# A change to a kernel

A Trainium2 kernel in raw Bass for eight cores. Each change is traced through the code before it is run; then its result is given, and at the end why.

## The inputs

From the reference program:

~~~python
D_MODEL = 1024
BATCH = 8
SEQ = 2048
DEPTH = 2
DEC_BATCH = 128
DEC_SEQ = 1
PAST_LEN = 16384
N_EVEN = (DEPTH + 1) // 2
N_ODD = DEPTH // 2
EPS = 1e-6
MEM_LEN = 256
X_HEADS = 4
X_HEAD_DIM = D_MODEL // X_HEADS
D_A = D_MODEL // 2
CONV_A_W = 31
D_B = D_MODEL // 2
POOL_WINDOWS = (2, 4, 8, 16)
MAX_POOL = 16
POOL_GROUP_DIM = D_B // len(POOL_WINDOWS)
D_C = D_MODEL // 2
C_HEADS = 4
C_HEAD_DIM = D_C // C_HEADS
CHUNK = 128
D_D = D_MODEL // 2
CONV_D_W = 3
D_FF = ((8 * D_MODEL + 3 * 256 - 1) // (3 * 256)) * 256
def setup_inputs(seed: int = 0) -> dict:
    key = jax.random.key(seed)
    ks = iter(jax.random.split(key, 40))
    f_in_even = 2 * D_A + D_B
    f_in_odd = 2 * D_C + 3 * D_D
    return {
        'x_prompt': _nrm(next(ks), (BATCH, SEQ, D_MODEL), 1.0),
        'x_sample': _nrm(next(ks), (DEC_BATCH, DEC_SEQ, D_MODEL), 1.0),
        'mem_prompt': _nrm(next(ks), (BATCH, MEM_LEN, D_MODEL), 1.0),
        'state_convA': _nrm(next(ks), (N_EVEN, DEC_BATCH, CONV_A_W - 1, D_A), 0.5),
        'state_poolB': _nrm(next(ks), (N_EVEN, DEC_BATCH, MAX_POOL - 1, D_B), 1.0),
        'state_convD': _nrm(next(ks), (N_ODD, DEC_BATCH, CONV_D_W - 1, D_D), 0.5),
        'cache_mem_k': _nrm(next(ks), (DEPTH, DEC_BATCH, MEM_LEN, X_HEADS, X_HEAD_DIM), 1.0),
        'cache_mem_v': _nrm(next(ks), (DEPTH, DEC_BATCH, MEM_LEN, X_HEADS, X_HEAD_DIM), 1.0),
        'norm_mix': 1.0 + _nrm(next(ks), (DEPTH, D_MODEL), 0.01),
        'norm_x': 1.0 + _nrm(next(ks), (DEPTH, D_MODEL), 0.01),
        'norm_ffn': 1.0 + _nrm(next(ks), (DEPTH, D_MODEL), 0.01),
        'norm_final': 1.0 + _nrm(next(ks), (D_MODEL,), 0.01),
        'w_in_even': _nrm(next(ks), (N_EVEN, D_MODEL, f_in_even), D_MODEL ** -0.5),
        'conv_a_w': _nrm(next(ks), (N_EVEN, CONV_A_W, D_A), CONV_A_W ** -0.5),
        'conv_a_b': _nrm(next(ks), (N_EVEN, D_A), 0.01),
        'ln_a_g': 1.0 + _nrm(next(ks), (N_EVEN, D_A), 0.01),
        'ln_a_b': _nrm(next(ks), (N_EVEN, D_A), 0.01),
        'pool_b_w': _nrm(next(ks), (N_EVEN, len(POOL_WINDOWS), POOL_GROUP_DIM, POOL_GROUP_DIM), POOL_GROUP_DIM ** -0.5),
        'pool_b_scale': 1.0 + _nrm(next(ks), (N_EVEN, D_B), 0.1),
        'w_out_even': _nrm(next(ks), (N_EVEN, D_A + D_B, D_MODEL), (D_A + D_B) ** -0.5),
        'w_in_odd': _nrm(next(ks), (N_ODD, D_MODEL, f_in_odd), D_MODEL ** -0.5),
        'ln_c_g': 1.0 + _nrm(next(ks), (N_ODD, D_C), 0.01),
        'ln_c_b': _nrm(next(ks), (N_ODD, D_C), 0.01),
        'ws_c': _nrm(next(ks), (N_ODD, C_HEADS, CHUNK, CHUNK), CHUNK ** -0.5),
        'bs_c': 1.0 + _nrm(next(ks), (N_ODD, C_HEADS, CHUNK), 0.01),
        'conv_d_w': _nrm(next(ks), (N_ODD, CONV_D_W, D_D), CONV_D_W ** -0.5),
        'w_out_odd': _nrm(next(ks), (N_ODD, D_C + D_D, D_MODEL), (D_C + D_D) ** -0.5),
        'wq_x': _nrm(next(ks), (DEPTH, D_MODEL, D_MODEL), D_MODEL ** -0.5),
        'wk_x': _nrm(next(ks), (DEPTH, D_MODEL, D_MODEL), D_MODEL ** -0.5),
        'wv_x': _nrm(next(ks), (DEPTH, D_MODEL, D_MODEL), D_MODEL ** -0.5),
        'wo_x': _nrm(next(ks), (DEPTH, D_MODEL, D_MODEL), D_MODEL ** -0.5),
        'w_gate': _nrm(next(ks), (DEPTH, D_MODEL, D_FF), D_MODEL ** -0.5),
        'w_up': _nrm(next(ks), (DEPTH, D_MODEL, D_FF), D_MODEL ** -0.5),
        'w_down': _nrm(next(ks), (DEPTH, D_FF, D_MODEL), D_FF ** -0.5),
    }
~~~

## The kernel

This version passes the check below. Parts that the changes do not touch are left out, as marked.

~~~python
import numpy as np
import concourse.bass as bass
import concourse.mybir as mybir
from concourse.bass_utils import run_bass_kernel_spmd
from contextlib import ExitStack
F32 = mybir.dt.float32
BF16 = mybir.dt.bfloat16
I32 = mybir.dt.int32
ALU = mybir.AluOpType
AF = mybir.ActivationFunctionType
AX = mybir.AxisListType
NCORE = 8
D = 1024
SEQ = 2048
NS = 16
DFF = 2816
EPS = 1e-6
S = "s"
PT4 = (0, 1, 2, 3)
# ... lines 20 to 23 left out
UNITS = [(g, f, n) for g, us in enumerate(FFN) for f, n in us]
LAST = len(UNITS) - 1
F_LAST = range(UNITS[LAST][1], UNITS[LAST][1] + UNITS[LAST][2])
# ... lines 27 to 30 left out
KVH = [(0, 0), (0, 1), (1, 0), (1, 1)]
# ... lines 32 to 50 left out
        self.before = {}
        self.after = {}
# ... lines 53 to 59 left out
    def tick(self, kind, key, by=1, frees=None):
        self.n[kind] += by
        self.value[kind, key] = self.n[kind]
        if frees is not None:
            self.after.setdefault(frees, {})[kind] = self.n[kind]
        return self.sem.get(kind), by
    def land(self, kind, key):
        return self.tick(kind, key, 16)
    def bank(self, key, hold=False):
        while self.turn % 8 in self.held:
            self.turn += 1
        b = self.turn % 8
        self.turn += 1
        if hold:
            self.held.add(b)
        self.bank_of[key] = b
        self.before[key] = self.last[b]
        self.last[b] = key
        return b
# ... lines 79 to 87 left out
    def wait_ge(self, kind, key):
        self.wait_value(kind, self.t.value[kind, key] if self.e.real else self.t.value.get((kind, key), 1))
# ... lines 90 to 93 left out
    def bank(self, key, hold=False):
        b = self.t.bank(key, hold)
        for kind, v in self.t.freed(key):
            self.wait_value(kind, v)
        return b
class Dry:
    real = False
    def then_inc(self, sem, by):
        return self
    def wait_ge(self, sem, v):
        return self
# ... lines 105 to 123 left out
def build_program():
# ... lines 125 to 146 left out
    with ExitStack() as es:
        T = Table()
        def sbt(name, shape, dt):
            return es.enter_context(nc.sbuf_tensor(name, list(shape), dt))
        xT = [sbt("xT%d" % t, [128, 8, 512], F32) for t in PT4]
        xS = sbt("xS", [128, 8, NS], F32)
# ... lines 153 to 156 left out
        ident_f = sbt("ident_f", [128, 128], F32)
# ... lines 158 to 162 left out
        eps_t = sbt("eps_t", [128, 1], F32)
# ... lines 164 to 188 left out
        smv = [sbt("smv%d" % i, [128, 16], F32) for i in range(2)]
        slots = sbt("slots", [128, 12288], F32)
        WW = 11640
        W = sbt("W", [128, WW], F32)
        pb = [es.enter_context(nc.psum_tensor("pb%d" % i, [128, 512], F32)) for i in range(8)]
# ... lines 194 to 209 left out
        def bk(key):
            return pb[T.bank_of[key]]
# ... lines 212 to 245 left out
        sta = ktw[0:120, 0:1024].rearrange("p (j f) -> p j f", f=256)
        wrep = vpw[0:120, 0:256]
# ... lines 248 to 289 left out
        gF = av(W, 30720, [128, D], F32)
        ys = [av(W, 35008, [128, D], F32), av(W, 39104, [128, D], F32), av(hA, 0, [128, D], F32), av(hA, 4096, [128, D], F32)]
        def hbuf(n, t):
            return hT[t] if n[:3] == "ffn" else hT[t % 2]
# ... lines 294 to 299 left out
        def x_ready(n, t):
            if n == "mix0":
                return "a_x", t
            o = {"x0": "m0", "ffn0": "a0", "x1": "m1", "ffn1": "a1"}.get(n)
            if o is not None:
                return "v_add", (o, t)
            return "v_add", ("d", 0, 3, t)
# ... lines 307 to 397 left out
        def sp_hist(p, hf):
            cols = slice(256 * hf, 256 * hf + 256)
# ... lines 400 to 409 left out
        def y_buf(t, s):
            return 0 if t == S else (1 + 4 * t + s) % 4
        def y_steps():
            return [(S, 0)] + [(t, s) for t in PT4 for s in range(4)]
# ... lines 414 to 488 left out
        def pool_kvw(p, h):
            i, hf = KVH[h]
# ... lines 491 to 682 left out
        def pe_x(p, t, blocks):
            e = p.e
            for s in blocks:
                i = xbuf(t, s)
                p.wait_ge(xsem(t, s), (t, s if t > 1 else 3))
                for kq in range(2):
                    b = p.bank(("x", t, s, kq))
                    for k4 in range(4):
                        kc = kq * 4 + k4
# ... lines 692 to 877 left out
        def pe_attn(p, l, mixer_out):
            e = p.e
            sample = pe_attn_sample(p, l)
# ... lines 881 to 892 left out
            def transposed(t, s):
                for i in range(2):
                    T.drop(("s", l, t, s, i))
                p.wait_ge("v_pn", (l, t, s))
                b = p.bank(("pt", l, t, s))
                for h in range(4):
                    for mc in range(2):
                        j = h * 2 + mc
                        i = e.transpose(out=bf(b)[:, j * 128:(j + 1) * 128], in_=Pn[s % 2][:, h, mc * 128:(mc + 1) * 128], identity=ident_b[:])
                i.then_inc(*T.tick("m_pt", (l, t, s)))
# ... lines 903 to 917 left out
            for t in PT4:
                scores(t, 0)
                scores(t, 1)
                if t == 0:
                    p.wait_ge("v_h", ("x%d" % l, S))
                    proj_sample(p, ("qs", l), [lambda kc, f0=f0: Wq[:, kc, f0:f0 + 128] for f0 in range(0, 1024, 128)]).then_inc(*T.tick("m_q", (l, S)))
# ... lines 924 to 928 left out
                next(sample, None)
                transposed(t, 1)
                scores(t, 3)
                filler(t, 2)
# ... lines 933 to 941 stand in the diff
                filler(t, 4)
                next(sample, None)
# ... lines 944 to 951 left out
                if 0 < t < 3:
                    pe_rms(p, "ffn%d" % l, t - 1)
                next(sample, None)
            pe_gu(p, l, 1, 1)
            next(sample, None)
# ... lines 957 to 965 stand in the diff
                pass
            pe_out_sample(p, "a%d" % l, Wo, oS)
            pe_down(p, l, 0, 0, (0, 4))
            pe_rms(p, "ffn%d" % l, S)
            pe_down(p, l, 0, 0, (4, 8))
# ... lines 971 to 1033 left out
        def pe_gu(p, l, f, t):
            u = unit_of(f)
            q = f - UNITS[u][1]
            p.wait_ge("d_gu%d" % (u % 2), (l, u, 1))
            p.wait_ge("v_h", ("ffn%d" % l, t))
            for j, kind in enumerate("gu"):
                proj(p, (kind, l, f, t), lambda kc: gu[u % 2][j][:, kc, q * 128:(q + 1) * 128], hT[t]).then_inc(*T.tick("m_" + kind, (l, f, t)))
# ... lines 1041 to 1045 left out
        def pe_down(p, l, g, t, part=(0, 8), half=None):
            n = g_len(g)
            p.wait_ge("d_dn%d" % (g % 2), (l, g))
            p.wait_ge("v_act", (l, g_first(g) + n - 1, t))
            if t == S:
                b = p.bank(("ds", l, g))
                for oc in range(8):
                    i = group(p, pb[b][:, oc * NS:(oc + 1) * NS], [(dn[g % 2][:, j, oc * 128:(oc + 1) * 128], actS[:, j, :]) for j in range(n)])
                i.then_inc(*T.tick("m_d", (l, g, S)))
                return
            for oc in range(*part):
                tk = slice(0, 512) if half is None else slice(256 * half, 256 * half + 256)
                b = p.bank(("d", l, g, t, oc, half))
                group(p, pb[b][:, tk], [(dn[g % 2][:, j, oc * 128:(oc + 1) * 128], act[:, j, t, tk]) for j in range(n)]).then_inc(*T.tick("m_d", (l, g, t, oc, half)))
                T.tick("m_d", (l, g, t, oc), 0)
        def pe_ffn(p, l):
            side = pe_side(p) if l == 0 else iter(())
            for u in range(2, len(UNITS)):
# ... lines 1064 to 1080 left out
                pe_down(p, l, g, S)
                pe_down(p, l, g, 1)
                pe_rms(p, "mix1", 0)
                pe_down(p, l, g, 2)
                pe_rms(p, "mix1", S)
                pe_rms(p, "mix1", 1)
                pe_down(p, l, g, 3)
# ... lines 1088 to 1116 stand in the diff
        def pe_v(p, t):
            h = hT[t % 2]
            p.wait_ge("v_h", ("mix1", t))
            for s in range(4):
                b = p.bank(("v", t, s))
                group(p, pb[b][:, :], [(h[:, kc, s * 128:(s + 1) * 128], WC[:, kc, 512:1024]) for kc in range(8)]).then_inc(*T.tick("m_v", (t, s)))
        def pe_u(p, t):
            for c in range(4):
                proj(p, ("u", "o", t, c), lambda kc: WC[:, kc, c * 128:(c + 1) * 128], hT[t % 2]).then_inc(*T.tick("m_oddu", (t, c)))
        def pe_chb(p, t):
            for c in range(4):
                p.wait_ge("d_od%d" % (c // 2), 2)
                for k, i in (("c", 1), ("h", 2), ("b", 0)):
                    proj(p, ("od", t, c, k), lambda kc: WD[c // 2][:, kc, i, (c % 2) * 128:(c % 2) * 128 + 128], hT[t % 2]).then_inc(*T.tick("m_odd", (t, c, k)))
        def pe_chb_sample(p):
            proj_sample(p, "chbs", [lambda kc, i=i, c=c: WD[c // 2][:, kc, i, (c % 2) * 128:(c % 2) * 128 + 128] for i in (1, 2, 0) for c in range(4)]).then_inc(
# ... lines 1133 to 1142 left out
        def act_prog(p):
# ... lines 1144 to 1158 left out
            act_rstd(p, "mix0", 0)
            p.wait_ge("m_x", S)
            e.activation(out=xS[:], in_=bk(("x", S))[:, 0:8 * NS].rearrange("p (a t) -> p a t", t=NS), func=AF.Copy).then_inc(*T.tick("a_x", S, frees=("x", S)))
            act_sq(p, "mix0", S)
# ... lines 1163 to 1173 stand in the diff
            act_in(p, 1)
            act_kv(p, 0)
            act_kv(p, 1)
            for t in (1, 2):
                act_x(p, t + 1, (0, 1))
                act_x(p, t + 1, (2, 3))
                act_sq(p, "mix0", t + 1)
# ... lines 1181 to 1202 left out
            for g in range(4):
                i = e.activation(out=yS[:, 4 + g, :], in_=bk("pools")[:, g * NS:(g + 1) * NS], func=AF.Identity, scale=prm[:, C_PBS + g:C_PBS + g + 1])
            i.then_inc(*T.tick("a_pooly", S, frees="pools"))
            act_q(p, 0, 0, 0, 3)
            act_sq(p, "x0", S)
            act_ln(p, 3)
# ... lines 1209 to 1214 stand in the diff
            act_uv_sample(p)
            act_v(p, 0)
# ... lines 1217 to 1233 left out
            act_sq(p, "x1", 1)
            act_rstd(p, "x1", 1)
# ... lines 1236 to 1238 left out
        def act_x(p, t, blocks):
            if t == 3:
# ... lines 1241 to 1257 stand in the diff
                    p.wait_ge("v_h", (p.norm_s, S))
                p.e.activation(out=hS[:], in_=xS[:], func=AF.Square).then_inc(*T.tick("a_sq", (n, S)))
                return
# ... lines 1261 to 1274 stand in the diff
            p.wait_ge("m_rms", (n, t))
            if t == S:
                p.norm_s = n
            elif rstd_of(n, t) is rstd2:
# ... lines 1279 to 1284 left out
            else:
                if p.norm is not None:
                    p.wait_ge("v_h", p.norm)
                p.norm = (n, t)
            p.e.activation(out=r, in_=b[:, 0:NS] if t == S else b[:, :], func=AF.Ln, bias=eps_t[:, 0:1], scale=1.0).then_inc(*T.tick("a_ln", (n, t), frees=("rms", n, t)))
            p.wait_ge("a_ln", (n, t))
            p.e.activation(out=r, in_=r, func=AF.Exp, scale=-0.5).then_inc(*T.tick("a_rstd", (n, t)))
        def act_kv(p, h):
            i, hf = KVH[h]
            for mc in range(2):
# ... lines 1295 to 1299 left out
                p.e.dma_start(out=(o_pk, o_pv)[i][0, mc * 128:(mc + 1) * 128, hf * 512:(hf + 1) * 512], in_=stg[mc]).then_inc(*T.land("d_stg%d" % mc, (h, mc)))
# ... lines 1301 to 1321 left out
        def act_in(p, t):
            e = p.e
            for c in range(4):
# ... lines 1325 to 1328 left out
                p.wait_ge("m_even", (t, c, "z"))
                p.wait_ge("v_zh", (t, "in"))
# ... lines 1331 to 1337 stand in the diff
            p.wait_ge("m_even", S)
            p.e.activation(out=aS[2][:], in_=b[:, 64:128].rearrange("p (c t) -> p c t", t=NS), func=AF.Sigmoid).then_inc(*T.tick("a_sig", S))
            p.e.activation(out=aS[0][:], in_=b[:, 128:192].rearrange("p (c t) -> p c t", t=NS), func=AF.Copy).then_inc(*T.tick("a_zb", S, frees="evs"))
        def act_conv(p, t):
            e = p.e
            for c in range(4):
# ... lines 1344 to 1347 left out
                bias = prm[:, C_AB + c:C_AB + c + 1]
                e.activation(out=ca[:, c, :], in_=b[:, :], func=AF.Identity, bias=bias, scale=1.0).then_inc(*T.tick("a_cab", (t, c, "f"), frees=("conv", t, c)))
                e.activation(out=yTe[:, c, :], in_=b[:, :], func=AF.Identity, bias=bias, scale=1.0).then_inc(*T.tick("a_cab", (t, c), frees=("conv", t, c)))
                e.activation(out=csq[:, c, :], in_=b[:, :], func=AF.Square, bias=bias, scale=1.0).then_inc(*T.tick("a_csq", (t, c), frees=("conv", t, c)))
        def act_pooly(p, t):
            for g in range(4):
                p.wait_ge("m_pool", (t, g))
                p.e.activation(out=yTe[:, 4 + g, :], in_=bk(("pool", t, g))[:, :], func=AF.Identity, scale=prm[:, C_PBS + g:C_PBS + g + 1]).then_inc(
                    *T.tick("a_pooly", (t, g), frees=("pool", t, g)))
        def act_ln(p, t):
# ... lines 1358 to 1362 left out
            e.activation(out=tmp1, in_=b[:, :], func=AF.Square).then_inc(*T.tick("a_lnt", (t, "m2")))
            e.activation(out=tmp2, in_=b[:, :], func=AF.Copy).then_inc(*T.tick("a_lnt", (t, "mu"), frees=("lnm", t)))
            p.wait_ge("v_lnt", t)
            e.activation(out=tmp1, in_=tmp1, func=AF.Ln, bias=eps_t[:, 0:1], scale=1.0).then_inc(*T.tick("a_lnt", (t, "ln")))
            p.wait_ge("a_lnt", (t, "ln"))
            e.activation(out=tmp1, in_=tmp1, func=AF.Exp, scale=-0.5).then_inc(*T.tick("a_lnt", (t, "rs")))
        def act_lny(p, t):
            for c in range(4):
                p.wait_ge("v_lny", (t, c))
                p.e.activation(out=yTe[:, c, :], in_=ca[:, c, :], func=AF.Silu, scale=prm[:, C_LAG + c:C_LAG + c + 1], bias=prm[:, C_LAB + c:C_LAB + c + 1]).then_inc(
                    *T.tick("a_lny", (t, c)))
# ... lines 1374 to 1390 left out
        def act_tok(p, key, stage, nrow, after=None):
# ... lines 1392 to 1395 left out
        def act_q(p, l, t, lo, hi):
            for fc in range(lo, hi):
                p.wait_ge("m_q", (l, t, fc))
                if l and t == 0 and fc == 0:
                    p.wait_ge("v_yg", (3, 3))
                p.e.activation(out=qT[:, fc, :], in_=bk(("q", l, t, fc))[:, :], func=AF.Identity, scale=0.0625).then_inc(*T.tick("a_q", (l, t, fc), frees=("q", l, t, fc)))
        def act_attn(p, l):
            e = p.e
            sample = act_attn_sample(p, l)
            def probs(t, s):
# ... lines 1406 to 1414 left out
                for h in range(4):
                    e.activation(out=Pun[r][:, h, :], in_=bk(("s", l, t, s, h // 2))[:, (h % 2) * 256:(h % 2) * 256 + 256], func=AF.Exp,
                                 bias=sm2[r][:, h:h + 1], scale=1.0, accum_out=sm2[r][:, 4 + h:5 + h]).then_inc(*T.tick("a_p", (l, t, s, h), frees=("s", l, t, s, h // 2)))
            def transposed(t, s):
                p.wait_ge("m_pt", (l, t, s))
                e.activation(out=PT[:, :, s * 128:(s + 1) * 128], in_=bf(T.bank_of["pt", l, t, s]).rearrange("p (a t) -> p a t", t=128), func=AF.Copy).then_inc(
                    *T.tick("a_pt", (l, t, s), frees=("pt", l, t, s)))
            def filler(t, part):
                if part >= 2:
                    if t < 3:
# ... lines 1425 to 1431 stand in the diff
                    p.wait_ge("m_q", (l, S))
                    e.activation(out=qS[:], in_=bk(("qs", l))[:, 0:8 * NS].rearrange("p (a t) -> p a t", t=NS), func=AF.Identity, scale=0.0625).then_inc(
                        *T.tick("a_q", (l, S), frees=("qs", l)))
                probs(t, 1)
# ... lines 1436 to 1459 stand in the diff
                if 0 < t < 3:
                    act_rstd(p, "ffn%d" % l, t - 1)
                next(sample, None)
            act_silu(p, l, 1, 1)
# ... lines 1464 to 1473 stand in the diff
                pass
            act_sq(p, "ffn%d" % l, S)
            act_rstd(p, "ffn%d" % l, S)
            for u in range(2):
                act_silu_sample(p, l, u)
        def act_attn_sample(p, l):
# ... lines 1480 to 1491 left out
            e.activation(out=S_sm, in_=bk(("ss", l))[:, 0:256], func=AF.Exp, bias=sms[:, 0:1], scale=1.0, accum_out=sms[:, 4:5]).then_inc(
# ... lines 1493 to 1506 left out
        def act_silu(p, l, f, t):
            if (f, t) == (0, 0):
                p.silus = 0
                p.before = []
            if len(p.before) >= 2:
                p.wait_ge("v_act", p.before[-2])
            p.wait_ge("m_g", (l, f, t))
            p.e.activation(out=silu_buf(p), in_=bk(("g", l, f, t))[:, :], func=AF.Silu).then_inc(*T.tick("a_silu", (l, f, t), frees=("g", l, f, t)))
            p.before.append((l, f, t))
# ... lines 1516 to 1521 left out
        def act_ffn(p, l):
            side = act_side(p) if l == 0 else iter(())
            for u in range(2, len(UNITS)):
# ... lines 1525 to 1534 left out
                if u % 2 == 0 or g < 3:
                    continue
                act_sq(p, "mix1", 0)
                act_rstd(p, "mix1", 0)
                act_sq(p, "mix1", S)
                act_sq(p, "mix1", 1)
                act_rstd(p, "mix1", S)
# ... lines 1542 to 1586 stand in the diff
            p.e.activation(out=aS[0][:], in_=b[:, 0:64].rearrange("p (c t) -> p c t", t=NS), func=AF.Copy).then_inc(*T.tick("a_vs", "u"))
            p.e.activation(out=aS[1][:], in_=b[:, 64:128].rearrange("p (c t) -> p c t", t=NS), func=AF.Copy).then_inc(*T.tick("a_vs", "v", frees="uvs"))
        def act_v(p, t):
            for s in range(4):
                m = smv[s % 2]
                p.wait_ge("v_vst", (t, s))
                p.e.activation(out=m[:, 10:11], in_=m[:, 9:10], func=AF.Ln, bias=eps_t[:, 0:1], scale=1.0).then_inc(*T.tick("a_vr", (t, s, "ln")))
                p.wait_ge("a_vr", (t, s, "ln"))
                p.e.activation(out=m[:, 10:11], in_=m[:, 10:11], func=AF.Exp, scale=-0.5).then_inc(*T.tick("a_vr", (t, s)))
# ... lines 1596 to 1607 left out
        def dve_prog(p):
            e = p.e
            p.wait_ge("p_const", "ident")
            e.tensor_copy(out=ident_b[:], in_=ident_f[:]).then_inc(*T.tick("v_const", "id"))
            e.tensor_tensor(out=mask32, in0=ident_f[:, 0:32], in1=ident_f[:, 32:64], op=ALU.add).then_inc(*T.tick("v_const", "m1"))
# ... lines 1613 to 1618 stand in the diff
            dve_h(p, "mix0", 0)
            dve_h(p, "mix0", S)
# ... lines 1621 to 1629 left out
            e.tensor_tensor(out=CW, in0=bk("w4")[:, 0:128].unsqueeze(2).to_broadcast([128, 128, 32]), in1=mask32.unsqueeze(1).to_broadcast([128, 128, 32]),
                            op=ALU.mult).then_inc(*T.tick("v_prm", "CW", frees="w4"))
            dve_h(p, "mix0", 1)
            dve_in(p, 1)
            for t in (1, 2):
                dve_out(p, "m0", t - 1)
                dve_h(p, "mix0", t + 1)
# ... lines 1637 to 1654 stand in the diff
            p.wait_ge("m_u", (0, len(UNITS) - 1, S))
            e.tensor_copy(out=bsH, in_=bsF).then_inc(*T.tick("v_const", "bsH"))
# ... lines 1657 to 1659 left out
            e.tensor_scalar(out=bsH, in0=bsH, scalar1=ident_f[0:2, 0:1], scalar2=None, op0=ALU.mult).then_inc(*T.tick("v_const", "bs0"))
            p.wait_ge("v_const", "bs0")
            e.scalar_tensor_tensor(out=bs2, in0=bsF, scalar=ident_f[0:2, 1:2], in1=bsH, op0=ALU.mult, op1=ALU.add).then_inc(*T.tick("v_const", "bs2"))
# ... lines 1663 to 1668 left out
            for t in PT4:
                for h in range(4):
                    p.wait_ge("m_gate", (t, h))
                    p.wait_ge("a_u", (t, h))
                    e.tensor_tensor(out=yTo[:, h, :], in0=u_sb[:, h, :], in1=bk(("gate", t, h))[:, :], op=ALU.mult).then_inc(*T.tick("v_yg", (t, h), frees=("gate", t, h)))
# ... lines 1674 to 1685 left out
        def dve_h(p, n, t):
            e = p.e
            p.wait_ge("a_rstd", (n, t))
            g0 = gcol(n)
            if t == S:
                e.tensor_tensor(out=tS[:], in0=xS[:], in1=rstdS[:].unsqueeze(1).to_broadcast([128, 8, NS]), op=ALU.mult).then_inc(*T.tick("v_ht", n))
                p.wait_ge("v_ht", n)
                e.tensor_tensor(out=hS[:], in0=tS[:], in1=prm[:, g0:g0 + 8].unsqueeze(2).to_broadcast([128, 8, NS]), op=ALU.mult).then_inc(
                    *T.tick("v_h", (n, S)))
                return
            for k in range(8):
                dve_hk(p, n, t, k)
# ... lines 1698 to 1711 left out
        def dve_out(p, n, t, part=(0, 8)):
            for oc in range(*part):
                p.wait_ge("m_out", (n, t, oc))
                p.e.tensor_tensor(out=xT[t][:, oc, :], in0=xT[t][:, oc, :], in1=bk(("out", n, t, oc))[:, :], op=ALU.add).then_inc(
# ... lines 1716 to 1718 left out
        def dve_out_sample(p, n):
            p.wait_ge("m_out", (n, S))
            p.e.tensor_tensor(out=xS[:], in0=xS[:], in1=bk(("out", n, S))[:, 0:8 * NS].rearrange("p (a t) -> p a t", t=NS), op=ALU.add).then_inc(
                *T.tick("v_add", (n, S), frees=("out", n, S)))
        def dve_in(p, t):
            e = p.e
            if t:
                for half in range(2):
                    p.wait_ge("d_z4%d" % half, (t - 1, 3, 3))
# ... lines 1728 to 1730 left out
            for c in range(4):
                b = bk(("ev", t, c, "a"))
                p.wait_ge("a_sig", (t, c))
                if t == 3:
                    e.tensor_tensor(out=zaP[:, c, :], in0=b[:, 482:512], in1=tmp0[:, 482:512], op=ALU.mult).then_inc(*T.tick("v_zh", 3, frees=("ev", t, c, "a")))
                e.tensor_tensor(out=za[:, c, 30:542], in0=b[:, :], in1=tmp0, op=ALU.mult).then_inc(*T.tick("v_za", (t, c), frees=("ev", t, c, "a")))
# ... lines 1737 to 1746 stand in the diff
                e.tensor_copy(out=zaH[:], in_=za[:, :, 512:542]).then_inc(*T.tick("v_zh", (t, "out")))
                p.wait_ge("v_zh", (t, "out"))
# ... lines 1749 to 1755 left out
        def dve_lny(p, t, cs):
            p.wait_ge("a_lnt", (t, "rs"))
            for c in cs:
                p.e.tensor_tensor(out=ca[:, c, :], in0=ca[:, c, :], in1=tmp2, op=ALU.subtract).then_inc(*T.tick("v_lnt", (t, c)))
                p.wait_ge("v_lnt", (t, c))
                p.e.tensor_tensor(out=ca[:, c, :], in0=ca[:, c, :], in1=tmp1, op=ALU.mult).then_inc(*T.tick("v_lny", (t, c)))
        def dve_pool(p, t, g):
# ... lines 1763 to 1770 left out
            e.tensor_tensor(out=Sa[:, 1:527], in0=z[:, 1:527], in1=z[:, 0:526], op=ALU.add).then_inc(*T.tick("v_pool", (t, g, 0)))
            cur = Sa
            for i, (lo, by) in enumerate(((3, 2), (7, 4), (15, 8))[:g]):
                p.wait_ge("v_pool", (t, g, i))
                nxt = Sb if cur is Sa else Sa
                e.tensor_tensor(out=nxt[:, lo:527], in0=cur[:, lo:527], in1=cur[:, lo - by:527 - by], op=ALU.add).then_inc(*T.tick("v_pool", (t, g, i + 1)))
                cur = nxt
            p.wait_ge("v_pool", (t, g, g))
            i = e.scalar_tensor_tensor(out=pooled[:, g, :], in0=cur[:, 15:527], scalar=1.0 / win, in1=z[:, 15:527], op0=ALU.mult, op1=ALU.subtract)
            if t == 0:
                n = win - 1
                i.then_inc(*T.tick("v_pool", (t, g, "p")))
                e.tensor_tensor(out=aS[2][:, 0, 0:n], in0=cur[:, 15:15 + n], in1=invc[:, 0:n], op=ALU.mult).then_inc(*T.tick("v_pool", (t, g, "f")))
# ... lines 1784 to 1794 stand in the diff
            p.wait_ge("m_hist", ("b", hf))
            e.tensor_copy(out=histB[:, cs, :], in_=bk(("histB", hf))[:, 0:32].rearrange("p (c t) -> p c t", t=NS)).then_inc(*T.tick("v_hist", ("B", hf), frees=("histB", hf)))
        def dve_side(p):
# ... lines 1798 to 1808 left out
            e.tensor_tensor(out=std, in0=std, in1=wdrep, op=ALU.mult).then_inc(*T.tick("v_hist", "d0"))
            p.wait_ge("v_hist", "d0")
            e.tensor_tensor(out=std[:, 0, :], in0=std[:, 0, :], in1=std[:, 1, :], op=ALU.add).then_inc(*T.tick("v_hist", "prodD"))
            yield
            p.wait_ge("m_prm", "ws")
            e.tensor_copy(out=wsT[:].rearrange("p h j -> p (h j)"), in_=bk("ws")[:, :]).then_inc(*T.tick("v_prm", "ws", frees="ws"))
            yield
            p.wait_ge("m_hist", "d")
            e.tensor_copy(out=histD[:], in_=bk("histD")[:, 0:64].rearrange("p (c t) -> p c t", t=NS)).then_inc(*T.tick("v_hist", "D", frees="histD"))
# ... lines 1818 to 1846 left out
        def dve_attn(p, l):
            e = p.e
            sample = dve_attn_sample(p, l)
# ... lines 1850 to 1857 left out
            def norm(t, s):
# ... lines 1859 to 1873 left out
            for t in PT4:
# ... lines 1875 to 1899 left out
                next(sample, None)
                next(ahead, None)
                if 0 < t < 3:
                    behind = dve_h_steps(p, "ffn%d" % l, t - 1)
                next(sample, None)
            dve_act(p, l, 1, 1)
            next(sample, None)
# ... lines 1907 to 1915 stand in the diff
                pass
            dve_out_sample(p, "a%d" % l)
            dve_down(p, l, 0, 0, (0, 4))
            dve_h(p, "ffn%d" % l, S)
            dve_down(p, l, 0, 0, (4, 8))
# ... lines 1921 to 1962 left out
        def dve_act(p, l, f, t):
            if (f, t) == (0, 0):
                p.silus = 0
            p.wait_ge("a_silu", (l, f, t))
            p.wait_ge("m_u", (l, f, t))
            g = UNITS[unit_of(f)][0]
            p.e.tensor_tensor(out=act[:, f - g_first(g), t, :], in0=silu_buf(p), in1=bk(("u", l, f, t))[:, :], op=ALU.mult).then_inc(
                *T.tick("v_act", (l, f, t), frees=("u", l, f, t)))
# ... lines 1971 to 1979 left out
        def dve_down(p, l, g, t, part=(0, 8), half=None):
            if t == S:
                p.wait_ge("m_d", (l, g, S))
                p.e.tensor_tensor(out=xS[:], in0=xS[:], in1=bk(("ds", l, g))[:, 0:8 * NS].rearrange("p (a t) -> p a t", t=NS), op=ALU.add).then_inc(
                    *T.tick("v_add", ("d", l, g, S), frees=("ds", l, g)))
                return
            for oc in range(*part):
                tk = slice(0, 512) if half is None else slice(256 * half, 256 * half + 256)
                p.wait_ge("m_d", (l, g, t, oc, half))
                p.e.tensor_tensor(out=xT[t][:, oc, tk], in0=xT[t][:, oc, tk], in1=bk(("d", l, g, t, oc, half))[:, tk], op=ALU.add).then_inc(
                    *T.tick("v_add", ("d", l, g, t), frees=("d", l, g, t, oc, half)))
                T.tick("v_add", ("d", l, g, t, oc, half), 0)
        def dve_ffn(p, l):
            side = dve_side(p) if l == 0 else iter(())
            for u in range(2, len(UNITS)):
# ... lines 1995 to 2011 left out
                dve_down(p, l, g, S)
                dve_down(p, l, g, 1)
                dve_h(p, "mix1", 0)
                dve_down(p, l, g, 2)
                dve_h(p, "mix1", S)
                dve_h(p, "mix1", 1)
                dve_down(p, l, g, 3)
# ... lines 2019 to 2055 stand in the diff
                m = smv[s % 2]
                p.wait_ge("m_v", (t, s))
                e.bn_stats(out=m[:, 0:6], in_=bk(("v", t, s))[:, :]).then_inc(*T.tick("v_vn", (t, s, "st")))
                p.wait_ge("v_vn", (t, s, "st"))
                e.bn_aggr(out=m[:, 8:10], in_=m[:, 0:6]).then_inc(*T.tick("v_vst", (t, s)))
            def scaled(s):
                m, v = smv[s % 2], vt[s % 2]
                p.wait_ge("a_vr", (t, s))
                e.tensor_scalar(out=v, in0=bk(("v", t, s))[:, :], scalar1=m[:, 8:9], scalar2=m[:, 10:11], op0=ALU.subtract, op1=ALU.mult).then_inc(
                    *T.tick("v_vn", (t, s, "n"), frees=("v", t, s)))
                p.wait_ge("v_vn", (t, s, "n"))
                e.tensor_tensor(out=v, in0=v, in1=gC, op=ALU.mult).then_inc(*T.tick("v_vn", (t, s, "g")))
                p.wait_ge("v_vn", (t, s, "g"))
                e.tensor_tensor(out=v, in0=v, in1=bC, op=ALU.add).then_inc(*T.tick("v_vt", (t, s)))
                p.wait_ge("v_vt", (t, s))
                e.tensor_copy(out=vb[:, s, :], in_=v).then_inc(*T.tick("v_vb", (t, s)))
# ... lines 2072 to 2123 left out
        T.sem = {k: es.enter_context(nc.semaphore(k)) for k in SEMS}
# ... lines 2125 to 2184 left out
~~~

## The check

Each version is built for the chip and then run in the instruction-level simulator with its race detector on. The run must end, and the outputs must be finite and agree with the reference within bounds. A version can fail by a data race, a semaphore race, a deadlock, NaN or inf, wrong values, a read of memory that it has not written, or a refusal by the build. The simulator fills memory that was never written with NaN and refuses most reads of bytes that still belong to an earlier tile.

## Change 1, to the kernel above

~~~diff
--- before.py
+++ after.py
@@ -933,9 +933,9 @@
                 next(sample, None)
                 if t < 2:
                     pe_rms(p, "x%d" % l, t + 2)
+                transposed(t, 2)
                 if t == 3:
                     pe_rms(p, "ffn%d" % l, 2)
-                transposed(t, 2)
                 filler(t, 3)
                 next(sample, None)
                 transposed(t, 3)
@@ -957,9 +957,11 @@
             pe_out(p, "a%d" % l, Wo, oT, 3)
             next(sample, None)
             pe_gu(p, l, 0, 2)
+            next(sample, None)
+            pe_gu(p, l, 1, 2)
             pe_rms(p, "ffn%d" % l, 3)
             next(sample, None)
-            for f, t in ((1, 2), (2, 0), (2, 1), (0, 3), (2, 2), (1, 3), (2, 3), (3, 0), (3, 1), (3, 2), (3, 3)):
+            for f, t in ((2, 0), (2, 1), (2, 2), (0, 3), (1, 3), (2, 3), (3, 0), (3, 1), (3, 2), (3, 3)):
                 pe_gu(p, l, f, t)
                 next(sample, None)
             for _ in sample:
@@ -1088,29 +1090,37 @@
         def pe_end(p):
             p.wait_ge("d_gu%d" % (LAST % 2), (1, LAST, 1))
             pe_gu_sample(p, 1, LAST)
-            for t in PT4:
+            for t in (0, 1):
                 for f in F_LAST:
                     pe_gu(p, 1, f, t)
                 pe_down(p, 1, 3, t - 1 if t else S)
-                if t:
-                    pe_y(p, t - 2 if t > 1 else S)
-            pe_down(p, 1, 3, 3, half=0)
-            pe_y(p, 2)
-            pe_down(p, 1, 3, 3, half=1)
-            pe_y(p, 3)
-        def pe_y(p, t):
+            pe_y(p, S, 0)
+            for t in (2, 3):
+                for i, f in enumerate(F_LAST):
+                    pe_gu(p, 1, f, t)
+                    pe_y(p, t - 2, i)
+                pe_down(p, 1, 3, t - 1, (0, 4))
+                pe_y(p, t - 2, 3)
+                pe_down(p, 1, 3, t - 1, (4, 8))
+            for half in range(2):
+                pe_down(p, 1, 3, 3, (0, 4), half)
+                pe_y(p, 2, 2 * half)
+                pe_down(p, 1, 3, 3, (4, 8), half)
+                pe_y(p, 2, 2 * half + 1)
+            for s in range(4):
+                pe_y(p, 3, s)
+        def pe_y(p, t, s):
             n = NS if t == S else 128
-            for s in range(1 if t == S else 4):
-                for kq in range(2):
-                    if t == S:
-                        p.wait_ge("v_add", ("d", 1, 3, S))
-                    else:
-                        p.wait_ge("v_add", ("d", 1, 3, t, 4 * kq + 3, None) if t < 3 else ("d", 1, 3, 3, 4 * kq + 3, s // 2))
-                    b = p.bank(("y", t, s, kq))
-                    for k4 in range(4):
-                        kc = kq * 4 + k4
-                        i = p.e.transpose(out=pb[b][0:n, k4 * 128:(k4 + 1) * 128], in_=xS[:, kc, :] if t == S else xT[t][:, kc, s * 128:(s + 1) * 128], identity=ident_f[:])
-                    i.then_inc(*T.tick("m_y", (t, s, kq)))
+            for kq in range(2):
+                if t == S:
+                    p.wait_ge("v_add", ("d", 1, 3, S))
+                else:
+                    p.wait_ge("v_add", ("d", 1, 3, t, 4 * kq + 3, None) if t < 3 else ("d", 1, 3, 3, 4 * kq + 3, s // 2))
+                b = p.bank(("y", t, s, kq))
+                for k4 in range(4):
+                    kc = kq * 4 + k4
+                    i = p.e.transpose(out=pb[b][0:n, k4 * 128:(k4 + 1) * 128], in_=xS[:, kc, :] if t == S else xT[t][:, kc, s * 128:(s + 1) * 128], identity=ident_f[:])
+                i.then_inc(*T.tick("m_y", (t, s, kq)))
         def pe_uv_sample(p):
             p.wait_ge("v_h", ("mix1", S))
             proj_sample(p, "uvs", [lambda kc, f0=f0: WC[:, kc, f0:f0 + 128] for f0 in range(0, 1024, 128)]).then_inc(*T.tick("m_oddu", S))
@@ -1163,11 +1173,11 @@
             act_rstd(p, "mix0", S)
             act_in(p, 0)
             act_x(p, 1, range(4))
+            act_sq(p, "mix0", 1)
             for mc in range(2):
                 p.wait_ge("m_mem", mc)
                 e.activation(out=memT[:, :, mc * 128:(mc + 1) * 128], in_=bf(T.bank_of["mem", mc]).rearrange("p (a t) -> p a t", t=128), func=AF.Copy).then_inc(
                     *T.tick("a_mem", mc, frees=("mem", mc)))
-            act_sq(p, "mix0", 1)
             act_rstd(p, "mix0", 1)
             act_pooly(p, 0)
             act_conv(p, 0)
@@ -1209,6 +1219,7 @@
             act_q(p, 0, 0, 3, 5)
             act_kt(p)
             act_rstd(p, "x0", S)
+            act_q(p, 0, 0, 5, 8)
             act_lny(p, 3)
             act_attn(p, 0)
             act_ffn(p, 0)
@@ -1241,17 +1252,19 @@
                 for mc in range(2):
                     p.wait_ge("d_stg%d" % mc, (3, mc))
             for s in blocks:
-                for kq in range(2):
+                for kq in range(1 if t == 0 else 2):
                     p.wait_ge("m_x", (t, s, kq))
                     p.e.activation(out=xT[t][:, kq * 4:kq * 4 + 4, s * 128:(s + 1) * 128], in_=bk(("x", t, s, kq))[:, :].rearrange("p (a t) -> p a t", t=128), func=AF.Copy).then_inc(
                         *T.tick("a_x", t, frees=("x", t, s, kq)))
                 if t == 0:
                     T.tick("a_x", (0, s), 0)
                     p.wait_ge("a_x", (0, s))
+                    p.wait_ge("v_prm", ("x", s))
                     p.e.activation(out=hT[0][:, :, s * 128:(s + 1) * 128], in_=xT[0][:, :, s * 128:(s + 1) * 128], func=AF.Square).then_inc(*T.tick("a_sq", ("mix0", 0)))
-        def act_sq(p, n, t):
-            halves = n[:3] == "ffn" and t == 3
-            if not halves:
+        def act_sq(p, n, t, half=None):
+            if half == 0:
+                p.wait_ge("v_add", ("a" + n[3], t, 3))
+            else:
                 p.wait_ge(*x_ready(n, t))
             if t == S:
                 if p.norm_s is not None:
@@ -1261,14 +1274,12 @@
             after = h_free(n, t)
             if after is not None:
                 p.wait_ge(*after)
-            if halves:
+            if n[:3] == "ffn" and t == 3:
                 p.wait_ge("v_act", (int(n[3]), 1, 1))
-                p.wait_ge("v_add", ("a" + n[3], 3, 3))
-                p.e.activation(out=hbuf(n, t)[:, 0:4, :], in_=xT[t][:, 0:4, :], func=AF.Square)
-                p.wait_ge(*x_ready(n, t))
-                p.e.activation(out=hbuf(n, t)[:, 4:8, :], in_=xT[t][:, 4:8, :], func=AF.Square).then_inc(*T.tick("a_sq", (n, t)))
-                return
-            p.e.activation(out=hbuf(n, t), in_=xT[t][:], func=AF.Square).then_inc(*T.tick("a_sq", (n, t)))
+            ks = slice(0, 8) if half is None else slice(4 * half, 4 * half + 4)
+            i = p.e.activation(out=hbuf(n, t)[:, ks, :], in_=xT[t][:, ks, :], func=AF.Square)
+            if half != 0:
+                i.then_inc(*T.tick("a_sq", (n, t)))
         def act_rstd(p, n, t):
             r = rstd_of(n, t)
             b = bk(("rms", n, t))
@@ -1331,7 +1342,9 @@
                 e.activation(out=zb[:, c, 15:527], in_=bk(("ev", t, c, "z"))[:, :], func=AF.Copy).then_inc(*T.tick("a_zb", (t, c), frees=("ev", t, c, "z")))
                 if c == 1 and t:
                     act_ln(p, t - 1)
-            if t:
+                if c == 2 and t == 3:
+                    act_lny(p, 2)
+            if 0 < t < 3:
                 act_lny(p, t - 1)
         def act_in_sample(p):
             b = bk("evs")
@@ -1425,7 +1438,8 @@
                         act_q(p, l, t + 1, *((0, 3), (3, 6), (6, 8))[part - 2])
                     else:
                         act_silu(p, l, *((0, 0), (0, 1), (1, 0))[part - 2])
-            act_q(p, l, 0, 5 if l == 0 else 0, 8)
+            if l:
+                act_q(p, l, 0, 0, 8)
             for t in PT4:
                 probs(t, 0)
                 if t == 0:
@@ -1436,24 +1450,28 @@
                 next(sample, None)
                 transposed(t, 0)
                 probs(t, 2)
+                if t == 3:
+                    act_sq(p, "ffn%d" % l, 2, 0)
                 next(sample, None)
                 norm = ("x%d" % l, t + 2) if t < 2 else ("ffn%d" % l, 2) if t == 3 else None
                 if norm is not None:
-                    act_sq(p, *norm)
+                    act_sq(p, *norm, *((1,) if t == 3 else ()))
                 transposed(t, 1)
                 probs(t, 3)
                 filler(t, 2)
                 next(sample, None)
-                if norm is not None:
+                if norm is not None and t < 3:
                     act_rstd(p, *norm)
                 transposed(t, 2)
+                if t == 3:
+                    act_rstd(p, *norm)
                 filler(t, 3)
                 next(sample, None)
                 transposed(t, 3)
                 filler(t, 4)
+                next(sample, None)
                 if 0 < t < 3:
                     act_sq(p, "ffn%d" % l, t - 1)
-                next(sample, None)
                 for e_ in range(8):
                     p.wait_ge("m_o", (l, t, e_))
                     e.activation(out=oT[:, e_, :], in_=bk(("o", l, t, e_))[:, :], func=AF.Copy).then_inc(*T.tick("a_o", (l, t, e_), frees=("o", l, t, e_)))
@@ -1464,10 +1482,13 @@
             next(sample, None)
             next(sample, None)
             act_silu(p, l, 0, 2)
-            act_sq(p, "ffn%d" % l, 3)
+            act_sq(p, "ffn%d" % l, 3, 0)
+            act_sq(p, "ffn%d" % l, 3, 1)
+            next(sample, None)
+            act_silu(p, l, 1, 2)
             act_rstd(p, "ffn%d" % l, 3)
             next(sample, None)
-            for f, t in ((1, 2), (2, 0), (2, 1), (0, 3), (2, 2), (1, 3), (2, 3), (3, 0), (3, 1), (3, 2), (3, 3)):
+            for f, t in ((2, 0), (2, 1), (2, 2), (0, 3), (1, 3), (2, 3), (3, 0), (3, 1), (3, 2), (3, 3)):
                 act_silu(p, l, f, t)
                 next(sample, None)
             for _ in sample:
@@ -1542,45 +1563,41 @@
                 act_rstd(p, "mix1", 1)
         def act_end(p):
             act_silu_sample(p, 1, LAST)
-            for t in PT4:
+            for t in (0, 1):
                 for f in F_LAST:
                     act_silu(p, 1, f, t)
-                if t:
-                    act_y(p, t - 2 if t > 1 else S)
-            act_y(p, 2)
-            act_y(p, 3)
-        def act_y(p, tile):
-            e = p.e
-            def rstd_y(i):
-                t, s = steps[i]
-                n = NS if t == S else 128
-                m = smv[i % 2]
-                p.wait_ge("v_ys", (t, s))
-                if i >= 2:
-                    p.wait_ge("v_y", steps[i - 2])
-                e.activation(out=m[0:n, 3:4], in_=m[0:n, 2:3], func=AF.Ln, bias=eps_t[0:n, 0:1], scale=1.0 / D).then_inc(*T.tick("a_yr", (t, s, "ln")))
-                p.wait_ge("a_yr", (t, s, "ln"))
-                e.activation(out=m[0:n, 3:4], in_=m[0:n, 3:4], func=AF.Exp, scale=-0.5).then_inc(*T.tick("a_yr", (t, s)))
+            act_y(p, S, 0)
+            for t in (2, 3):
+                for i, f in enumerate(F_LAST):
+                    act_silu(p, 1, f, t)
+                    act_y(p, t - 2, i)
+                act_y(p, t - 2, 3)
+            for t in (2, 3):
+                for s in range(4):
+                    act_y(p, t, s)
+        def act_y(p, t, s):
+            e = p.e
             steps = y_steps()
-            if tile == S:
+            i = steps.index((t, s))
+            n = NS if t == S else 128
+            b = y_buf(t, s)
+            m = smv[i % 2]
+            if t == S:
                 p.wait_ge("m_out", ("a1", S))
-            if tile == 0:
+            if t == 0:
                 p.wait_ge("m_u", (1, F_LAST[-1], 0))
-            for i, (t, s) in enumerate(steps):
-                if t != tile:
-                    continue
-                n = NS if t == S else 128
-                b = y_buf(t, s)
-                if i >= 4:
-                    p.wait_ge("d_oy%d" % b, steps[i - 4])
-                for kq in range(2):
-                    p.wait_ge("m_y", (t, s, kq))
-                    e.activation(out=ys[b][0:n, kq * 512:(kq + 1) * 512], in_=bk(("y", t, s, kq))[0:n, :], func=AF.Square, accum_out=smv[i % 2][0:n, kq:kq + 1]).then_inc(
-                        *T.tick("a_ysq", (t, s)))
-                if i and s:
-                    rstd_y(i - 1)
-                if s == 3 or t == S:
-                    rstd_y(i)
+            if i >= 2:
+                p.wait_ge("v_y", steps[i - 2])
+            if i >= 4:
+                p.wait_ge("d_oy%d" % b, steps[i - 4])
+            for kq in range(2):
+                p.wait_ge("m_y", (t, s, kq))
+                e.activation(out=ys[b][0:n, kq * 512:(kq + 1) * 512], in_=bk(("y", t, s, kq))[0:n, :], func=AF.Square, accum_out=m[0:n, kq:kq + 1]).then_inc(
+                    *T.tick("a_ysq", (t, s)))
+            p.wait_ge("v_ys", (t, s))
+            e.activation(out=m[0:n, 3:4], in_=m[0:n, 2:3], func=AF.Ln, bias=eps_t[0:n, 0:1], scale=1.0 / D).then_inc(*T.tick("a_yr", (t, s, "ln")))
+            p.wait_ge("a_yr", (t, s, "ln"))
+            e.activation(out=m[0:n, 3:4], in_=m[0:n, 3:4], func=AF.Exp, scale=-0.5).then_inc(*T.tick("a_yr", (t, s)))
         def act_uv_sample(p):
             b = bk("uvs")
             p.wait_ge("m_oddu", S)
@@ -1613,6 +1630,10 @@
             e.tensor_tensor(out=m32b, in0=ident_f[:, 64:96], in1=ident_f[:, 96:128], op=ALU.add).then_inc(*T.tick("v_const", "m2"))
             p.wait_ge("v_const", "m2")
             e.tensor_tensor(out=mask32, in0=mask32, in1=m32b, op=ALU.add).then_inc(*T.tick("v_const", "m3"))
+            for s in range(4):
+                p.wait_ge("m_x", (0, s, 1))
+                e.tensor_copy(out=xT[0][:, 4:8, s * 128:(s + 1) * 128], in_=bk(("x", 0, s, 1))[:, :].rearrange("p (a t) -> p a t", t=128)).then_inc(
+                    *T.tick("v_prm", ("x", s), frees=("x", 0, s, 1)))
             p.wait_ge("m_prm", "prm")
             e.tensor_copy(out=prm[:], in_=bk("prm")[:, 0:NPRM]).then_inc(*T.tick("v_prm", "prm", frees="prm"))
             p.wait_ge("v_prm", "prm")
@@ -1637,18 +1658,20 @@
                 dve_in(p, t + 1)
                 if t == 1:
                     dve_in_sample(p)
+            dve_taps(p, 0)
             dve_h(p, "x0", 0)
             dve_out(p, "m0", 2)
             dve_hist(p, 0)
+            dve_taps(p, 1)
             dve_hist(p, 1)
             dve_sconv(p)
-            dve_h(p, "x0", 1)
             dve_ln_sample(p, "a", aS[3])
             dve_pool_sample(p)
+            dve_h(p, "x0", 1)
             dve_out_sample(p, "m0")
             dve_lnvar(p, 3)
+            dve_lny(p, 3, range(4))
             dve_h(p, "x0", S)
-            dve_lny(p, 3, range(4))
             dve_attn(p, 0)
             dve_ffn(p, 0)
             p.wait_ge("d_bs", 0)
@@ -1737,10 +1760,10 @@
                 if t and c == 1:
                     dve_lnvar(p, t - 1)
                 if t and c == 2:
-                    dve_lny(p, t - 1, range(2))
+                    dve_lny(p, t - 1, range(4 if t == 3 else 2))
                 elif c == 1 or t == 0 and c < 3:
                     dve_pool(p, t, 0 if t else c)
-            if t:
+            if 0 < t < 3:
                 dve_lny(p, t - 1, range(2, 4))
             p.wait_ge("v_za", (t, 3))
             if t < 3:
@@ -1784,11 +1807,12 @@
                 p.wait_ge("v_pool", (t, g, "f"))
                 i = e.tensor_tensor(out=pooled[:, g, 0:n], in0=aS[2][:, 0, 0:n], in1=z[:, 15:15 + n], op=ALU.subtract)
             i.then_inc(*T.tick("v_pooled", (t, g)))
+        def dve_taps(p, hf):
+            p.wait_ge("d_hista", (hf, 7))
+            p.e.tensor_tensor(out=sta, in0=sta, in1=wrep.unsqueeze(1).to_broadcast([120, 4, 256]), op=ALU.mult).then_inc(*T.tick("v_hist", ("prod", hf)))
         def dve_hist(p, hf):
             e = p.e
             cs = slice(2 * hf, 2 * hf + 2)
-            p.wait_ge("d_hista", (hf, 7))
-            e.tensor_tensor(out=sta, in0=sta, in1=wrep.unsqueeze(1).to_broadcast([120, 4, 256]), op=ALU.mult).then_inc(*T.tick("v_hist", ("prod", hf)))
             p.wait_ge("m_hist", ("a", hf))
             e.tensor_tensor(out=histA[:, cs, :], in0=bk(("histA", hf))[:, 0:32].rearrange("p (c t) -> p c t", t=NS),
                             in1=prm[:, C_AB + 2 * hf:C_AB + 2 * hf + 2].unsqueeze(2).to_broadcast([128, 2, NS]), op=ALU.add).then_inc(*T.tick("v_hist", ("A", hf), frees=("histA", hf)))
@@ -1907,9 +1931,11 @@
             dve_out(p, "a%d" % l, 3)
             next(sample, None)
             dve_act(p, l, 0, 2)
+            next(sample, None)
+            dve_act(p, l, 1, 2)
             dve_h(p, "ffn%d" % l, 3)
             next(sample, None)
-            for f, t in ((1, 2), (2, 0), (2, 1), (0, 3), (2, 2), (1, 3), (2, 3), (3, 0), (3, 1), (3, 2), (3, 3)):
+            for f, t in ((2, 0), (2, 1), (2, 2), (0, 3), (1, 3), (2, 3), (3, 0), (3, 1), (3, 2), (3, 3)):
                 dve_act(p, l, f, t)
                 next(sample, None)
             for _ in sample:
@@ -2019,37 +2045,53 @@
         def dve_end(p):
             dve_act_sample(p, 1, LAST)
             p.wait_ge("d_gf", 0)
-            for t in PT4:
+            for t in (0, 1):
                 for f in F_LAST:
                     dve_act(p, 1, f, t)
                 dve_down(p, 1, 3, t - 1 if t else S)
-                if t:
-                    dve_y(p, t - 2 if t > 1 else S)
-            dve_down(p, 1, 3, 3, half=0)
-            dve_y(p, 2)
-            dve_down(p, 1, 3, 3, half=1)
-            dve_y(p, 3)
-        def dve_y(p, t):
-            e = p.e
+            p.unscaled = None
+            dve_y(p, S, 0)
+            dve_yscale(p)
+            for t in (2, 3):
+                for i, f in enumerate(F_LAST):
+                    dve_act(p, 1, f, t)
+                    dve_y(p, t - 2, i)
+                dve_down(p, 1, 3, t - 1, (0, 4))
+                dve_y(p, t - 2, 3)
+                dve_down(p, 1, 3, t - 1, (4, 6))
+                dve_yscale(p)
+                dve_down(p, 1, 3, t - 1, (6, 8))
+            for half in range(2):
+                dve_down(p, 1, 3, 3, (0, 4), half)
+                dve_y(p, 2, 2 * half)
+                dve_down(p, 1, 3, 3, (4, 6), half)
+                dve_yscale(p)
+                dve_down(p, 1, 3, 3, (6, 8), half)
+                dve_y(p, 2, 2 * half + 1)
+            for s in range(4):
+                dve_y(p, 3, s)
+            dve_yscale(p)
+        def dve_y(p, t, s):
+            steps = y_steps()
+            i = steps.index((t, s))
             n = NS if t == S else 128
-            steps = y_steps()
-            def total(s):
-                m = smv[steps.index((t, s)) % 2]
-                p.wait_ge("a_ysq", (t, s))
-                e.tensor_tensor(out=m[0:n, 2:3], in0=m[0:n, 0:1], in1=m[0:n, 1:2], op=ALU.add).then_inc(*T.tick("v_ys", (t, s)))
-            def scaled(s):
-                m = smv[steps.index((t, s)) % 2]
-                p.wait_ge("a_yr", (t, s))
-                for kq in range(2):
-                    cols = slice(kq * 512, (kq + 1) * 512)
-                    e.scalar_tensor_tensor(out=ys[y_buf(t, s)][0:n, cols], in0=bk(("y", t, s, kq))[0:n, :], scalar=m[0:n, 3:4], in1=gF[0:n, cols], op0=ALU.mult,
-                                           op1=ALU.mult).then_inc(*T.tick("v_y", (t, s), frees=("y", t, s, kq)))
-            count = 1 if t == S else 4
-            for s in range(count):
-                total(s)
-                if s:
-                    scaled(s - 1)
-            scaled(count - 1)
+            m = smv[i % 2]
+            dve_yscale(p)
+            p.wait_ge("a_ysq", (t, s))
+            p.e.tensor_tensor(out=m[0:n, 2:3], in0=m[0:n, 0:1], in1=m[0:n, 1:2], op=ALU.add).then_inc(*T.tick("v_ys", (t, s)))
+            p.unscaled = t, s
+        def dve_yscale(p):
+            if p.unscaled is None:
+                return
+            t, s = p.unscaled
+            p.unscaled = None
+            n = NS if t == S else 128
+            m = smv[y_steps().index((t, s)) % 2]
+            p.wait_ge("a_yr", (t, s))
+            for kq in range(2):
+                cols = slice(kq * 512, (kq + 1) * 512)
+                p.e.scalar_tensor_tensor(out=ys[y_buf(t, s)][0:n, cols], in0=bk(("y", t, s, kq))[0:n, :], scalar=m[0:n, 3:4], in1=gF[0:n, cols], op0=ALU.mult,
+                                         op1=ALU.mult).then_inc(*T.tick("v_y", (t, s), frees=("y", t, s, kq)))
         def dve_v(p, t):
             e = p.e
             def stats(s):
~~~

### Trace

1. Hunks in order.
 - `pe_attn`: `transposed(t, 2)` goes before `pe_rms` of ffn at t=3.
 - `pe_attn` tail: (1,2) comes ahead of the ffn-3 rms, (2,2) ahead of (0,3).
 - `pe_end`/`pe_y`: y is issued per block; its PSUM order changes.
 - `act_prog`: `act_sq("mix0",1)` moves up; `act_q(0,0,5,8)` moves before `act_lny(3)`.
 - `act_x`: for t=0 only kq 0 is copied, with a new wait on v_prm.
 - `act_sq`: takes a half. `act_in`: lny 2 comes early at t=3.
 - `act_attn`: half squares, later rstd at t=3, a sample step moved.
 - `act_end`/`act_y`: per block.
 - `dve_prog`: copies of x kq 1, `dve_taps`, reordered norms.
 - `dve_in`, tail and `dve_end`: matching changes.

2. x block of tile 0. DVE: `p.wait_ge("m_x", (0, s, 1))`, copy to `xT[0][:, 4:8, ...]`, tick v_prm ("x", s), `frees=("x", 0, s, 1)`. ACT copies kq 0 to 0:4, waits a_x (0, s), then v_prm ("x", s), then squares all 8 chunks. Both halves have a writer before that read. The copy is fp32 PSUM to SBUF, [128,4,128] on both sides, legal for VectorE. ACT and DVE read different banks, so no bank collision arises. Every v_prm tick in print is DVE's, in program order. a_x for tile 0 drops from 8 to 4, and values come from the table.
 Does a reader trust a_x alone? `x_ready("mix0",0)` returns a_x, but the squares for that tile are inside `act_x`. `dve_h("mix0",0)` waits a_rstd, which comes after m_rms and a_sq, so after v_prm.

3. Could those copies block DVE? They precede `p.wait_ge("m_prm", "prm")`. Tile 0 takes 8 banks, (0,0,0) to (0,3,1). If PE put prm exactly one place before them, (0,3,1) would need prm's bank, which DVE frees only afterwards. The PE order is in lines left out, so this stays an unproved risk.

4. `act_sq("mix0",1)` needs only a_x 1, made just before on the same engine, plus its h_free key. It delays no PE input, and the mem copies still precede `act_rstd`.

5. `act_q(0,0,5,8)` now precedes `act_lny(3)`. Could PE's q 5..7 need something from lny 3? q needs hT[0] from `dve_h("x0",0)`, early on DVE. The mixer output of tile 3, which needs lny 3, appears to be handed into attention as `mixer_out`; PE's exact order is left out. No cycle shows. DVE puts `dve_lny(3)` ahead of `dve_h("x0",S)`; lny needs act_ln 3, earlier on ACT, and `dve_h` needs a_rstd, also before `act_lny(3)`. It closes.

6. `dve_taps(0)` is earlier, `dve_taps(1)` sits directly after `dve_hist(0)`, exactly where the multiply ran before. sta is reloaded for half 1 only under d_hista (1,7). Half 0 waits d_hista (0,7) before the first multiply. Whether that DMA is queued behind something DVE makes in `dve_h("x0",0)` or `dve_out("m0",2)` is in unseen SP lines. `dve_h("x0",1)` is later, yet the next main rstd in print after it is x0 tile 2 in attention.

7. `act_in(3)`: after c=2, `act_lny(2)` waits v_lny (2,0..3). DVE at t=3, c=2 runs `dve_lny(2, range(4))` after za (3,2), which needs a_sig (3,2), earlier on ACT. c=3 is not needed. The trailing call is skipped on both engines, so no c is done twice.

8. `act_sq` halves. ffn 2 at t=3: half 0 waits v_add ("a0",2,3), writes chunks 0:4, no increment; half 1 waits x_ready, writes 4:8, ticks a_sq. Can PE see a_sq before half 0 lands? The Trainium skill's PSUM page calls the ScalarE queue strict FIFO, so the ticking Square is behind the first one, with only ScalarE work between. ffn 3 keeps its v_act (l,1,1) wait before both halves.
 The rstd now follows `transposed(3,2)`. PE order is transposed 2, rms, filler 3, the same. `transposed` needs v_pn (3,2); if DVE took the ffn-2 norm before norm(3,2), a cycle would appear. Those DVE lines are left out. probs(3,2) is issued much earlier, so DVE has its inputs.

9. Tail order: PE, ACT and DVE all run (0,2),(1,2), then (2,0),(2,1),(2,2),(0,3),(1,3),(2,3),(3,0..3). Per t, f still rises, so `v_act` of the last f covers the group. `p.silus` advances alike on ACT and DVE. ffn-3 squares depend on `dve_out` of tile 3, ahead of both acts. PE's rms follows gu (1,2), and ACT's silu (1,2) precedes its rstd; consistent. Sample steps number the same: one extra next, one loop entry fewer.

10. Length of F_LAST. The first two units span f 0..3; 22 tiles minus 4 leaves 18. Two units per group over three groups gives 3 each, so i runs 0..2 and s=3 follows. All blocks are issued once.

11. Banks at the end, assuming no held bank. Positions from t=2: g0 u0 y00(2,3) g1 u1 y01(6,7) g2 u2 y02(10,11) d0-3(12-15) y03(16,17) d4-7(18-21). A place needs the one eight back freed.
 - y02 needs y00: DVE's `dve_y(0,1)` begins with `dve_yscale`, needing only a_yr (0,0).
 - d2,d3 need y01: scaled at the start of `dve_y(0,2)`, after act f2, already issued.
 - d4,d5 need y02: scaled at `dve_y(0,3)`, after down 0..3.
 - y10 at 24,25 needs y03: scaled after down (4,6), issued by then.
 - Halves: D3 half 0 at 46,47 needs y13, scaled after down 2's (4,6). Half 1 at 56,57 needs y20, scaled after half 0's (4,6). 62,63 need y21: `dve_y(2,2)` scales it before waiting a_ysq (2,2). 68,69 need y22, scaled after half 1's (4,6). 74,75 need y23, scaled at `dve_y(3,0)`.
 No wait points forward in PE's stream.

12. ACT against DVE at the end. ACT y(0,1), i=2, waits v_y S, scaled at once. y(0,2) waits v_y (0,0), done at `dve_y(0,1)`. y(2,2) waits (2,0), after half 0's (4,6). y(3,2), i=15, waits (3,0), done at the start of `dve_y(3,1)`, which then waits a_ysq (3,1), issued earlier by ACT. The final `dve_yscale` takes (3,3).
 smv: column 3 of i-2 is read by the scale; the v_y wait stands before accum_out rewrites the pair. ys: `d_oy` of steps[i-4] precedes the Square; DVE writes after a_yr. ys[2], ys[3] lie in hA, bytes 0 to 8192; act_y at t=0 waits m_u of the last f, tile 0, so hT[0] is read out first. ys[0] and ys[1] come after the m_out ("a1",S) wait.

13. xT reads by `pe_y`: y(1,·) in t=3 waits v_add of tile 1, oc 3 and 7, made by DVE in t=2; y(3,s) waits half s//2. Keys with None match `dve_down` called without half. `p.unscaled` is set to None before first use in each pass.

14. Weighing. No printed fault stands. The riskiest access is ACT's Square over xT[0] chunks 4:8, now DVE's write, closed by `p.wait_ge("v_prm", ("x", s))`. What remains is a deadlock in unseen order: prm on PE, or DVE's norm before norm(3,2). The forecast is a pass.

Verdict before the run: it passes the check (chance of passing: 80 in 100).

### Result

The version passed the check. It also gave the right result on a Trainium2 chip.

## Why change 1 passed

A near version deadlocked:

~~~text
DeadlockException: Deadlock detected!
simulate(): machine quiescent with 5 timeline(s) still parked — deadlock:
  Core 0: ACT waits for PE, PE waits for DVE, DVE waits for ACT.
  Core 0: ACT is stuck at I-15740 (EventSemaphore, just before kernel.py:1595): m_y (Sem187) is 10 and must be >= 11. PE I-13368 (Matmult, kernel.py:1122) would add 1, but comes 4 instructions after I-13364, where PE is stuck; 23 more instructions would add to it.
[cut]
~~~

From that version to this one:

~~~diff
--- before.py
+++ after.py
@@ -2050,5 +2050,7 @@
                     dve_act(p, 1, f, t)
                 dve_down(p, 1, 3, t - 1 if t else S)
+            p.unscaled = None
             dve_y(p, S, 0)
+            dve_yscale(p)
             for t in (2, 3):
                 for i, f in enumerate(F_LAST):
@@ -2057,13 +2059,17 @@
                 dve_down(p, 1, 3, t - 1, (0, 4))
                 dve_y(p, t - 2, 3)
-                dve_down(p, 1, 3, t - 1, (4, 8))
+                dve_down(p, 1, 3, t - 1, (4, 6))
+                dve_yscale(p)
+                dve_down(p, 1, 3, t - 1, (6, 8))
             for half in range(2):
                 dve_down(p, 1, 3, 3, (0, 4), half)
                 dve_y(p, 2, 2 * half)
-                dve_down(p, 1, 3, 3, (4, 8), half)
+                dve_down(p, 1, 3, 3, (4, 6), half)
+                dve_yscale(p)
+                dve_down(p, 1, 3, 3, (6, 8), half)
                 dve_y(p, 2, 2 * half + 1)
             for s in range(4):
                 dve_y(p, 3, s)
-            dve_yscale(p, 3, 3)
+            dve_yscale(p)
         def dve_y(p, t, s):
             steps = y_steps()
@@ -2071,9 +2077,13 @@
             n = NS if t == S else 128
             m = smv[i % 2]
+            dve_yscale(p)
             p.wait_ge("a_ysq", (t, s))
             p.e.tensor_tensor(out=m[0:n, 2:3], in0=m[0:n, 0:1], in1=m[0:n, 1:2], op=ALU.add).then_inc(*T.tick("v_ys", (t, s)))
-            if i:
-                dve_yscale(p, *steps[i - 1])
-        def dve_yscale(p, t, s):
+            p.unscaled = t, s
+        def dve_yscale(p):
+            if p.unscaled is None:
+                return
+            t, s = p.unscaled
+            p.unscaled = None
             n = NS if t == S else 128
             m = smv[y_steps().index((t, s)) % 2]
~~~

The place most likely to break is PSUM bank reuse at the end. Numbering banks from the first gate of t=2, y(0,3) takes places 16 and 17, and y(1,0) takes 24 and 25, the same two banks of eight. PE's bank wait for y(1,0) therefore needs DVE's scale of y(0,3), which carries `frees=("y", t, s, kq)`. The rule is the code's: `bank()` waits for the releases of the bank's last key.

The near version scaled steps[i-1] only after `p.wait_ge("a_ysq", (t, s))`. So y(0,3) was scaled after ACT's Square of y(1,0), which needs PE's transposes of it, which need that bank. The message fits: S and tile 0 give m_y 10, and 11 is y(1,0) kq 0. The four transposes end at I-13368, so PE stuck at I-13364 is likely the bank wait; 34 - 11 leaves the 23. DVE's wait is not named; likely a_ysq (1,0).

The passing version puts `dve_yscale(p)` after `dve_down(p, 1, 3, t - 1, (4, 6))`, and also at the head of `dve_y` before the a_ysq wait. Either breaks this cycle. Only the first covers y(1,3), places 38 and 39, which output chunks 2 and 3 of half 0 need at 46 and 47 (not run).

The trace in hindsight. Step 11 decided it: it placed y03 at 16,17 and y10 at 24,25 and closed them with the scale "after down (4,6)". Its other places recount correctly. One clause of step 4 is false: "It delays no PE input". The moved Square now stands ahead of the two `memT` copies on ACT, which release PE's mem banks, so they wait behind it; the pass shows that no cycle came of this. 

Step 14 named the xT[0] chunk 4:8 Square as riskiest, while the near run shows that the y-bank release was. Steps 3, 5, 6 and 8 rested partly on left-out PE, SP and DVE lines; step 10 inferred three tiles per unit, step 11 assumed no held bank, and step 12 took hA to be hT[0]. The pass settles the doubts about prm's bank, the taps' DMA order and norm(3,2) as far as deadlock goes. The 34 m_y increments implied by the message agree with step 10's one issue per block.

To carry over. When a kernel with rotating PSUM banks interleaves blocks more finely across engines, number the bank turns and check that each release the next turn waits for is issued on its engine before any wait that depends on that turn.
